# A change to a kernel

A Trainium2 kernel in raw Bass. Each change is traced through the code before it is run; then its result is given, and at the end why.

## The inputs

From the reference program:

~~~python
D_MODEL = 1024
BATCH = 1
SEQ = 512
DEPTH = 1
N_HEADS_A = D_MODEL // 128
HEAD_DIM_A = 64
A_QK_WIDTH = N_HEADS_A * 2 * HEAD_DIM_A
A_V_WIDTH = N_HEADS_A * 2 * HEAD_DIM_A
N_HEADS_B = D_MODEL // 128
DK_B = 128
DV_B = 128
B_QK_WIDTH = N_HEADS_B * DK_B
B_V_WIDTH = N_HEADS_B * DV_B
CONV_B = 4
CHUNK_B = 64
N_BRANCH = 2
D_FF = ((8 * D_MODEL // 3 + 127) // 128) * 128
CONV_FF = 3
D_PLE = 256
N_BUCKETS = 32
MAX_DISTANCE = 128
Q_BLOCK = 128
EPS = 1e-6
NEG_INF = -1e30
SPLITS = (A_QK_WIDTH, A_QK_WIDTH, A_V_WIDTH, B_QK_WIDTH, B_QK_WIDTH, B_V_WIDTH, B_V_WIDTH, N_HEADS_B, N_HEADS_B, N_BRANCH * D_MODEL)
D_IN = sum(SPLITS)
kernel_name = "hybrid_diffattn_gdn_convffn_block"
_drawn_inputs = setup_inputs
def setup_inputs(seed: int = 0) -> dict:
    key = jax.random.key(seed)
    ks = jax.random.split(key, 26)
    f32 = jnp.float32
    nrm = lambda k, shape, s: jax.random.normal(k, shape, f32) * s
    gain = lambda k, shape: 1.0 + 0.02 * jax.random.normal(k, shape, f32)
    dt = jnp.exp(jax.random.uniform(ks[10], (DEPTH, N_HEADS_B), f32, math.log(1e-3), math.log(1e-1)))
    return {
        "x": nrm(ks[0], (BATCH, SEQ, D_MODEL), 1.0),
        "p": nrm(ks[1], (DEPTH, BATCH, SEQ, D_PLE), 1.0),
        "w_in": nrm(ks[2], (DEPTH, D_MODEL, D_IN), D_MODEL ** -0.5),
        "attn_norm": gain(ks[3], (DEPTH, D_MODEL)),
        "qnorm_a": gain(ks[4], (DEPTH, HEAD_DIM_A)),
        "knorm_a": gain(ks[5], (DEPTH, HEAD_DIM_A)),
        "lam_a": nrm(ks[6], (DEPTH, 4, HEAD_DIM_A), 0.1),
        "subln_a": gain(ks[7], (DEPTH, 2 * HEAD_DIM_A)),
        "rel_bias": nrm(ks[8], (N_BUCKETS, N_HEADS_A), 0.3),
        "conv_b": nrm(ks[9], (DEPTH, CONV_B, 2 * B_QK_WIDTH + B_V_WIDTH), CONV_B ** -0.5),
        "a_log_b": jnp.log(jax.random.uniform(ks[11], (DEPTH, N_HEADS_B), f32, 1.0, 16.0)),
        "dt_bias_b": dt + jnp.log(-jnp.expm1(-dt)),
        "onorm_b": gain(ks[12], (DEPTH, DV_B)),
        "w_br_a": nrm(ks[13], (DEPTH, A_V_WIDTH, D_MODEL), A_V_WIDTH ** -0.5),
        "w_br_b": nrm(ks[14], (DEPTH, B_V_WIDTH, D_MODEL), B_V_WIDTH ** -0.5),
        "w_out": nrm(ks[15], (DEPTH, D_MODEL, D_MODEL), D_MODEL ** -0.5),
        "ffn_norm": gain(ks[16], (DEPTH, D_MODEL)),
        "w_up": nrm(ks[17], (DEPTH, D_MODEL, 2 * D_FF), D_MODEL ** -0.5),
        "conv_ff": nrm(ks[18], (DEPTH, CONV_FF, 2 * D_FF), CONV_FF ** -0.5),
        "conv_ff_bias": nrm(ks[19], (DEPTH, 2 * D_FF), 0.01),
        "w_down": nrm(ks[20], (DEPTH, D_FF, D_MODEL), D_FF ** -0.5),
        "ple_norm": gain(ks[21], (DEPTH, D_MODEL)),
        "w_ple_gate": nrm(ks[22], (DEPTH, D_MODEL, D_MODEL), D_MODEL ** -0.5),
        "w_ple_proj": nrm(ks[23], (DEPTH, D_PLE, D_MODEL), D_PLE ** -0.5),
    }
def setup_inputs(seed=0):
    import zlib
    import numpy as np
    out = dict(_drawn_inputs(seed))
    spreads = {}
    factors = {'attn_norm': 3.555,
     'qnorm_a': 7.974,
     'knorm_a': 6.906,
     'subln_a': 52.531,
     'onorm_b': 42.52,
     'ffn_norm': 12.279,
     'conv_ff_bias': 24.311,
     'ple_norm': 200.0,
     'rel_bias': 4.738,
     'p': 8.0,
     'w_ple_gate': 8.0,
     'w_ple_proj': 8.0}
    for name, (base, spread) in spreads.items():
        noise = np.random.default_rng([zlib.crc32(name.encode()), seed]).standard_normal(out[name].shape)
        drawn = base * np.exp(spread * noise) if base else spread * noise
        out[name] = __import__('jax').numpy.asarray(drawn.astype(out[name].dtype))
    for name, factor in factors.items():
        out[name] = (out[name] * factor).astype(out[name].dtype)
    return out
~~~

## The kernel

This version passes the check below. Parts that the changes do not touch are left out, as marked.

~~~python
import math
from contextlib import ExitStack
import numpy as np
import concourse.bass as bass
from concourse import mybir
F32 = mybir.dt.float32
F32R = mybir.dt.float32r
ALU = mybir.AluOpType
ACT = mybir.ActivationFunctionType
AX_X = mybir.AxisListType.X
P = 128
T = 512
NT = T // P
D = 1024
KD = D // P
H = 8
HEAD = 64
SUB = 32
# ... lines 19 to 25 stand in the diff
PLE = 256
KP = PLE // P
PIECE = 2
EPS = 1e-6
NEG = -1e30
LAM_INIT = 0.8 - 0.6 * math.exp(0.0)
COLS = {"qa": 0, "ka": D, "va": 2 * D, "qb": 3 * D, "kb": 4 * D, "vb": 5 * D, "zb": 6 * D,
        "ba": 7 * D, "g0": 7 * D + 16, "g1": 8 * D + 16}
C_ID, C_CUM, C_HALF, C_ONES, C_MASK = range(5)
C_PICK = 5 * P
C_HOT = C_PICK + 16
LINE = 384
CONST_COLS = C_HOT + LINE
PA_ATTN, PA_FFN, PA_PLE, PA_CONV, PA_QN, PA_KN, PA_SUB, PA_ON = 0, 8, 16, 24, 120, 121, 122, 123
PA_TAP = (128, 128 + 44, 256)
PA_FBIAS = 256 + 44
def constants():
    c = np.zeros((P, CONST_COLS), np.float32)
    j, i = np.meshgrid(np.arange(P), np.arange(P), indexing="ij")
    def put(n, a):
        c[:, n * P:(n + 1) * P] = a
    put(C_ID, j == i)
    put(C_CUM, j <= i)
    put(C_HALF, j // HEAD == i // HEAD)
    put(C_ONES, np.ones((P, P)))
    put(C_MASK, np.where(j <= i, 0.0, NEG))
    r = 255 - np.arange(LINE)[::-1]
    n = np.maximum(r, 0)
    big = 16 + (np.log(np.maximum(n, 1) / 16) / math.log(128 / 16) * 16).astype(np.int64)
    bucket = np.where(n < 16, n, np.minimum(big, 31))
    hot = np.zeros((33, LINE), np.float32)
    hot[np.where(r >= 0, bucket, 32), np.arange(LINE)] = 1.0
    hot[31] -= 1.0
    c[0:33, C_HOT:] = hot
    c[:, C_PICK:C_HOT] = np.arange(P)[:, None] % 16 == np.arange(16)[None, :]
    return c
class Chunk:
    def __init__(self, number, slot, arrival, bank, uses):
        self.number = number
        self.slot = slot
        self.arrival = arrival
        self.bank = bank
        self.uses = uses
class Segment:
    def __init__(self, stream, turns, slots, banks):
        self.first, self.turns, self.slots, self.banks = stream.count, turns, slots, banks
        self.slot0, self.bank0 = dict(stream.slot), dict(stream.bank)
        stream.count += turns * len(slots)
        for s in slots:
            stream.slot[s] = stream.slot.get(s, 0) + turns
        for b in banks:
            stream.bank[b] = stream.bank.get(b, 0) + turns
    def at(self, n, turn=0):
        turn, n = turn + n // len(self.slots), n % len(self.slots)
        s, b = self.slots[n], self.banks[n]
        return Chunk(turn * len(self.slots) + (self.first + n), s,
                     turn * self.slots.count(s) + (self.slot0.get(s, 0) + self.slots[:n].count(s) + 1),
                     b, turn * self.banks.count(b) + (self.bank0.get(b, 0) + self.banks[:n].count(b)))
FIRST = ("qa", "ka", "va")
TURN = ("qb", "vb", "qa", "ka", "va", "zb")
LATE = ("qb", "vb", "zb")
KEY_BANKS = (5, 6, 7)
HEAD_BANKS = (1, 0, 2)
AHEAD = {"qa": 2, "ka": 2, "va": 2, "qb": 1, "vb": 1, "zb": 1}
class Stream:
    def __init__(self):
        self.count, self.slot, self.bank = 0, {}, {3: 1}
        self.ba = Segment(self, 1, [0], [0])
        def heads(n):
            k = self.count - 1
            return Segment(self, 1, [(self.count + i) % 4 for i in range(n)], [HEAD_BANKS[(k + i) % 3] for i in range(n)])
        self.keys = heads(H)
        self.first = heads(len(FIRST))
        self.lead = heads(len(TURN))
        self.heads = [heads(len(TURN)) for _ in range(H - 2)]
# ... lines 101 to 107 stand in the diff
        for name, n in FFN_ORDER:
            if name == "up":
                self.up[n] = Segment(self, FFN_PARTS[n] // 2, slots, four)
            else:
                self.down[n] = Segment(self, KD // 4, slots, four)
        self.ple = Segment(self, KD // 2, slots, four)
FFN_PARTS = (8, 8, 6)
FFN_FIRST = (0, 8, 16)
FFN_ORDER = (("up", 0), ("up", 1), ("down", 0), ("up", 2), ("down", 1), ("down", 2))
FFN_HALF = (0, 1, 0)
def build(nc, x, p, w_in, attn_norm, qnorm_a, knorm_a, lam_a, subln_a, rel_bias, conv_b, a_log_b,
          dt_bias_b, onorm_b, w_br_a, w_br_b, w_out, ffn_norm, w_up, conv_ff, conv_ff_bias, w_down,
          ple_norm, w_ple_gate, w_ple_proj, consts, out):
    stream = Stream()
    ctx = ExitStack()
    with ctx:
        def sb(name, shape, dt=F32, stack=ctx):
            return stack.enter_context(nc.sbuf_tensor(name, shape, dt))
        sems = {}
        def sem(name):
            if name not in sems:
                sems[name] = ctx.enter_context(nc.semaphore(name))
            return sems[name]
        raw = [sb(f"w_raw{s}", [P, KD, P]) for s in range(4)]
        whi = [sb(f"w_hi{s}", [P, KD, P], F32R) for s in range(4)]
        wlo = [sb(f"w_lo{s}", [P, KD, P], F32R) for s in range(4)]
        hn_hi = sb("hn_hi", [P, KD, T], F32R)
        hn_lo = sb("hn_lo", [P, KD, T], F32R)
        sq = sb("sq", [P, C_HOT])
        pt = sb("pt", [P, 3 * P])
        sums_r = sb("sums_r", [P, 2, P], F32R)
        sm = sb("sm", [P, 64])
        def const(n):
            return sq[:, n * P:(n + 1) * P]
        ident, cum, half, ones, mask = map(const, range(5))
        pick = sq[:, C_PICK:C_HOT]
        LOW, UP = slice(0, HEAD), slice(HEAD, P)
        def strip(b):
            return slice(SUB * b, SUB * (b + 1))
        room = ExitStack()
        mx_hi = sb("mx_hi", [P, KD, T], F32R, room)
        mx_lo = sb("mx_lo", [P, KD, T], F32R, room)
        room.close()
        room = ExitStack()
        u0, u1, s0, tn, vr0, vr1 = (sb(n, [P, T], F32, room) for n in ("u0", "u1", "s0", "tn", "vr0", "vr1"))
        p_tok = sb("p_tok", [P, NT, PLE], F32, room)
# ... lines 154 to 262 left out
        high_ready, low_ready, product_ready = sem("w_high"), sem("w_low"), sem("product")
# ... lines 264 to 281 left out
        def _(sp):
            def load(c, w, col0, k=KD, row0=0):
                if not isinstance(c.number, int):
                    split = sp.to_reg(c.number - 3)
                    sp.wait_ge(sem("consts_in"), 16)
                    sp.wait_ge(low_ready, split)
                elif c.number > 3:
                    sp.wait_ge(low_ready, c.number - 3)
# ... lines 290 to 340 left out
            for h in range(H - 2):
                for n, name in enumerate(TURN):
                    if n == 2:
                        rows_of(h + 1)
                    load(stream.heads[h].at(n), w_in0, h * P + (COLS[name] + AHEAD[name] * P))
# ... lines 346 to 349 left out
            for seg, gate, branch in ((stream.mix_a, COLS["g0"], bra0), (stream.mix_b, COLS["g1"], brb0)):
# ... lines 351 to 382 left out
            with sp.Fori(0, KD - 1) as n:
                sp.wait_ge(sem("y_ready"), n + 1)
                sp.dma_start(out[0, :, bass.ds(n * P, P)].rearrange("(t p) c -> p t c", p=P),
                             y_tok[:, :, bass.ds(n * P, P)]).then_inc(sem("stored"), 16)
            for half_ in range(2):
                ts = slice(2 * half_, 2 * half_ + 2)
                sp.wait_ge(sem("y_ready"), KD + half_)
                sp.dma_start(out[0, half_ * T // 2:(half_ + 1) * T // 2, (KD - 1) * P:D].rearrange("(t p) c -> p t c", p=P),
                             y_tok[:, ts, (KD - 1) * P:D]).then_inc(sem("stored"), 16)
            sp.wait_ge(sem("stored"), 16 * (KD + 1))
        @block.gpsimd
        def _(pool):
            def split(c, k=KD):
                pool.wait_ge(high_ready, c.number + 1)
                for k0 in range(0, k, PIECE):
                    ks = slice(k0, min(k0 + PIECE, k))
                    ins = pool.tensor_tensor(wlo[c.slot][:, ks, :], raw[c.slot][:, ks, :],
                                             whi[c.slot][:, ks, :].bitcast(F32), ALU.subtract)
                ins.then_inc(low_ready, 1)
            def both(c):
                if isinstance(c.number, int):
                    come, multiplied = c.arrival * 16, c.number - 3
                else:
                    come, multiplied = pool.to_reg(c.arrival * 16), pool.to_reg(c.number - 3)
                    pool.wait_ge(sem("consts_in"), 16)
                pool.wait_ge(arrived[c.slot], come)
                if not isinstance(multiplied, int) or multiplied > 0:
                    pool.wait_ge(product_ready, multiplied)
                pool.tensor_copy(whi[c.slot][:, :, :], raw[c.slot][:, :, :]).then_inc(high_ready, 1)
                split(c)
            pool.memset(o_a[:, 1:H + 1, :], 0.0).then_inc(sem("xf_set"), 1)
            pool.wait_ge(arrived[0], 16)
            pool.tensor_copy(whi[0][:, :, 0:16], raw[0][:, :, 0:16]).then_inc(high_ready, 1)
            pool.wait_ge(high_ready, 1)
            pool.tensor_tensor(whi[0][:, :, 16:32], raw[0][:, :, 0:16], whi[0][:, :, 0:16].bitcast(F32),
                               ALU.subtract).then_inc(low_ready, 1)
            for n in range(H):
                both(stream.keys.at(n))
            for c in [stream.first.at(n) for n in range(len(FIRST))] + [stream.lead.at(n) for n in range(len(TURN))]:
                both(c)
            def query_scale(h):
                pool.wait_ge(sem("a_r"), h * 2 + 1)
                pool.wait_ge(sem("a_scores"), h * 4 + 1)
                pool.tensor_tensor(qa[:, :], qa_raw[:, :], sqr[0][:, :], ALU.mult).then_inc(sem("q_scaled"), 1)
            for h in range(H - 2):
                for n in range(len(TURN)):
# ... lines 429 to 437 stand in the diff
            for n in range(len(LATE)):
                both(stream.late.at(n))
                if n == 1:
                    query_scale(H - 1)
            for n in range(13):
                both(stream.mix_a.at(n))
            for n in range(13, 16):
                split(stream.mix_a.at(n))
            segments = [(stream.mix_b, [KD] * 4), (stream.out, [KD] * 4)]
            for name, part in FFN_ORDER:
                if name == "up":
                    segments.append((stream.up[part], [KD] * 4))
                else:
                    segments.append((stream.down[part], [FFN_PARTS[part]] * 4))
            segments.append((stream.ple, [KD, KP] * 2))
            for seg, ks in segments:
                with pool.Fori(0, seg.turns) as n:
                    for q in range(4):
                        split(seg.at(q, n), ks[q])
        @block.tensor
        def _(pe):
            for name in ("a_turned", "a_scores"):
                pe.sem_inc(sem(name), 1)
            def gemm(c, x_hi, x_lo, k=KD, x0=0, more=None, ready=None):
                pe.wait_ge(low_ready, c.number + 1)
                if not isinstance(c.uses, int) or c.uses > 0:
                    pe.wait_ge(bank_free[c.bank], c.uses)
                acc = bank[c.bank][:, :]
                for i in range(k):
                    if ready is not None:
                        pe.wait_ge(sem(ready[0]), ready[1] + i + 1)
                    for n, (w, xx) in enumerate(((whi, x_hi), (whi, x_lo), (wlo, x_hi))):
                        last = i == k - 1 and n == 2
                        mm = pe.matmul(acc, w[c.slot][:, i, :], xx[:, x0 + i, :],
                                       start=(i == 0 and n == 0), stop=last)
                    if i < k - 1:
                        yield
                if more is not None:
                    mm = more(acc)
                mm.then_inc(product_ready, 1)
                yield
            def run(*gens):
                for g in gens:
                    for _ in g:
                        pass
            class Fill:
                def __init__(self, *gens):
                    self.gens = list(gens)
                def step(self, n=1):
                    for _ in range(n):
                        while self.gens:
                            try:
                                next(self.gens[0])
                                break
                            except StopIteration:
                                self.gens.pop(0)
# ... lines 494 to 520 left out
            def gate_products(i):
                pe.wait_ge(low_ready, 1)
# ... lines 523 to 646 left out
            def pair_low(g):
                b = (5, 7)[g]
                pe.wait_ge(sem("turned_back"), 1)
                for n in range(HALF):
                    m = g * HALF + n
                    at = slice(n * SUB, (n + 1) * SUB)
                    pe.matmul(bank[b][strip(1), at], dd[strip(0), m, SUB:2 * SUB], dd[strip(0), m, 0:SUB],
                              start=True, stop=True)
                    mm = pe.matmul(bank[b][strip(3), at], dd[strip(2), m, SUB:2 * SUB], dd[strip(2), m, 0:SUB],
                                   start=True, stop=True)
                mm.then_inc(sem("inverse_u"), 1)
# ... lines 658 to 704 left out
            def lead_turn(at, fill):
                f = Fill(*fill)
                f.step(1)
                scores(0, 0)
                f.step(6)
                turn_w(0, 0)
                f.step(1)
                scores(0, 1)
                f.step(8)
                turn_w(0, 1)
                f.step(1)
                scores(0, 2)
                f.step(8)
                turn_w(0, 2)
                f.step(1)
                scores(0, 3)
                k_turn(0)
                f.step(8)
                qk_sum(1, 0, at("qa"))
                turn_w(0, 3)
                v_turn(0)
                f.step(2)
                attend(0)
                f.step(3)
                attention_sum(0)
                f.step(2)
                qk_sum(1, 1, at("ka"))
                f.rest()
            def turn(h, at, fill, attention=True, more_a=True, steps=STEPS):
                a = h + 1
                f = Fill(*fill)
                before, scan = steps
                if attention:
                    scores(a, 0)
                else:
                    pe.wait_ge(sem("oa_done"), H + 1)
                f.step(before[0])
                pe.wait_ge(sem("q_silu"), h + 1)
                if h > 0:
                    pe.wait_ge(sem("ob_scaled"), h)
                    pe.wait_ge(sem("ob_sq"), h)
                else:
                    pe.wait_ge(sem("k_copied"), 1)
                for t in range(NT):
                    s = slice(t * P, (t + 1) * P)
                    mm = pe.matmul(tiles(6)[:, t, :], key(h)[:, s], qb[:, s], start=True, stop=True)
# ... lines 751 to 763 stand in the diff
                if attention:
                    scores(a, 1)
                pe.wait_ge(sem("vb_ready"), h + 1)
                pe.wait_ge(sem("qk_read"), h + 1)
                for t in range(NT):
# ... lines 769 to 775 stand in the diff
                    f.step(3)
                else:
                    f.step(before[3])
                if attention:
                    turn_w(a, 1)
                f.step(before[4])
                if attention:
                    scores(a, 2)
                    k_turn(a)
                if h < 2:
                    half_low(h)
                elif h < H // 2:
                    halves(h)
                f.step(before[5])
                if attention:
                    turn_w(a, 2)
                if h == 0:
                    half_high(0)
                if h == 1:
                    halves(1)
                f.step(before[6])
                if attention:
                    scores(a, 3)
                f.step(before[7])
                if more_a:
                    qk_sum(h + 2, 0, at("qa"))
                pe.wait_ge(sem("xf_ready"), min(h + 1, H // 2))
                pe.wait_ge(sem("xf_set"), 3)
                pe.wait_ge(sem("turned_read"), h + 1)
                pe.matmul(tiles(7)[:, 0, :], xf[:, h * NT, :], vbt[:, 0, :], start=True, stop=True).then_inc(sem("v_mm"), 1)
                if attention:
                    turn_w(a, 3)
                    v_turn(a)
                for t in range(NT):
                    ts = slice(t * P, (t + 1) * P)
                    if t > 0:
                        pe.wait_ge(sem("state"), h * 3 + t)
                        pe.matmul(tiles(7)[:, t, :], key(h)[:, ts], state[:, :], start=True, stop=True).then_inc(sem("ks"), 1)
                        pe.matmul(bank[6][:, ts], state[:, :], qeg[:, t, :], start=True, stop=False, skip_group_check=True)
                        f.step(scan[t][2])
                        pe.wait_ge(sem("v_rest"), h * 3 + t)
                        pe.matmul(tiles(7)[:, t, :], xf[:, h * NT + t, :], vbt[:, t, :], start=True, stop=True).then_inc(sem("v_mm"), 1)
                    f.step(scan[t][0])
                    pe.wait_ge(sem("vnew"), h * NT + (t + 1))
                    if t == 0 and h > 0:
                        pe.wait_ge(sem("ob_sum_read"), h)
                    if t < NT - 1:
                        pe.matmul(bank[5][:, 0:P], kdec[:, t, :], us[:, t, :], start=True, stop=True).then_inc(sem("kv"), 1)
                    if t == 0 and attention:
# ... lines 825 to 829 left out
                    if t == 0 and attention:
                        attend(a)
                    if attention and t == (1 if halves_oa(a) else 2):
# ... lines 833 to 835 left out
                if attention:
# ... lines 837 to 843 left out
            for h in range(H - 2):
                turn(h, place(stream.heads[h], TURN), fill_of(stream.heads[h], TURN), steps=STEPS if h > 0 else STEPS_FIRST)
            turn(H - 2, place(stream.late, LATE), fill_of(stream.late, LATE) + [gemm(stream.mix_a.at(q, 0), hn_hi, hn_lo) for q in range(2)],
                 more_a=False, steps=STEPS_LATE)
# ... lines 848 to 854 left out
            f = turn(H - 1, None, fill, attention=False, more_a=False, steps=STEPS_LAST)
# ... lines 856 to 867 left out
            mix(stream.mix_b, 0, ob_hi, ob_lo, ready=("o_split", H))
            with pe.Fori(1, KD // 2) as n:
                mix(stream.mix_b, n, ob_hi, ob_lo)
# ... lines 871 to 934 left out
        def _(act):
# ... lines 936 to 946 left out
            def high(c):
                act.wait_ge(arrived[c.slot], c.arrival * 16)
                if not isinstance(c.number, int) or c.number > 3:
                    act.wait_ge(product_ready, c.number - 3)
                done(nc.scalar.activation(whi[c.slot][:, :, :], raw[c.slot][:, :, :], ACT.Copy), high_ready, c.number + 1)
# ... lines 952 to 982 left out
            def prep_qk(h, n, c):
                dst = (qa_raw, ka_raw)[n]
                act.wait_ge(product_ready, c.number + 1)
# ... lines 986 to 1005 left out
            def prep_v(h, c):
                act.wait_ge(product_ready, c.number + 1)
# ... lines 1008 to 1024 left out
            def softmax(h, i):
                w = (i + 1) * P
                act.wait_ge(sem("a_nmax"), h * 4 + (i + 1))
                act.wait_ge(sem("a_turned"), h * 4 + i + 1)
                for j in range(2):
                    done(nc.scalar.activation(pr[j][:, 0:w], bank[3 + j][:, 0:w], ACT.Exp,
                                              bias=ast[:, 2 + j:3 + j], scale=-1.0, accum_out=ast[:, 4 + j:5 + j]),
                         "a_exp", h * 8 + (2 * i + j + 1) + 1)
            def keep_w(h, i):
                act.wait_ge(sem("a_turned"), h * 4 + (i + 1) + 1)
                done(nc.scalar.activation(wT[:, 0:i + 1, i * P:(i + 1) * P], tiles(3)[:, 0:i + 1, :], ACT.Copy),
                     "a_wT", h * 4 + (i + 1))
# ... lines 1037 to 1039 left out
            def first_tap(h, n, c):
                act.wait_ge(product_ready, c.number + 1)
# ... lines 1042 to 1063 left out
            def gate_z(h, c):
                s = silu[1][:, :]
                act.wait_ge(product_ready, c.number + 1)
# ... lines 1067 to 1153 left out
                act.wait_ge(sem("oa_sum"), h + 1)
                rsqrt(pr[1][:, :], bank[4][:, :], 1.0 / P, "oa_r", h + 1)
            def pair_copy(g):
                b = (5, 7)[g]
                act.wait_ge(sem("inverse_u"), g + 1)
                m = slice(g * ROWS // 2, (g + 1) * ROWS // 2)
                nc.scalar.activation(dd[strip(1), m, 0:SUB], groups(b, SUB)[strip(1), :, :], ACT.Copy)
                done(nc.scalar.activation(dd[strip(3), m, 0:SUB], groups(b, SUB)[strip(3), :, :], ACT.Copy), "inverse_ui", g + 1)
            def half_copy(g):
                b = (5, 7)[g % 2]
                act.wait_ge(sem("inverse_u"), g + 3)
                done(nc.scalar.activation(lt6[UP, 8 * g:8 * g + 8, :], groups(b, HEAD)[UP, :, :], ACT.Copy), "inverse_ui", g + 3)
            def lead_turn(at):
                softmax(0, 0)
                keep_w(0, 0)
                first_tap(0, 0, at("qb"))
                softmax(0, 1)
                keep_w(0, 1)
                first_tap(0, 2, at("vb"))
                head_exps(0)
                softmax(0, 2)
                silu_exp(0, 0)
                keep_w(0, 2)
                k_copy(0)
                prep_qk(1, 0, at("qa"))
                softmax(0, 3)
                silu_exp(0, 2)
                keep_w(0, 3)
                v_copy(0)
                prep_r(1, 0, at("qa"))
                first_decay()
                attention_square(0)
                prep_qk(1, 1, at("ka"))
                square_q(0)
                attention_root(0)
                prep_r(1, 1, at("ka"))
                prep_v(1, at("va"))
            def high_a(chunks):
                for k in chunks:
                    act.wait_ge(sem("oa_done"), k + 2)
                    done(nc.scalar.activation(oa_hi[:, k, :], o_a[:, k, :], ACT.Copy), "o_high", k + 1)
            def turn(h, at, gate_at, attention=True, more_a=True):
                a = h + 1
                if not attention:
                    high_a(range(H - 1, H))
                if attention:
# ... lines 1200 to 1215 stand in the diff
                    keep_w(a, 1)
                    if h == 0:
                        place_columns()
                    silu_exp(a, 0)
                    if h < 2:
                        half_copy(h)
                    elif h < H // 2:
                        if h + 1 < H // 2:
                            half_copy(h + 1)
                        half_take(h)
                    softmax(a, 2)
                    first_tap(a, 2, at("vb"))
                    head_exps(a)
                    keep_w(a, 2)
                    if h == 1:
                        half_copy(2)
                    if h < 2:
                        half_take(h)
                    k_copy(a)
                    if more_a:
                        prep_qk(h + 2, 0, at("qa"))
                    square_q(a)
                    softmax(a, 3)
                    silu_exp(a, 2)
                    keep_w(a, 3)
                    v_copy(a)
                    if more_a:
                        prep_r(h + 2, 0, at("qa"))
                    if not more_a:
                        high_a(range(2))
                    attention_square(a)
                    if more_a:
                        prep_qk(h + 2, 1, at("ka"))
                    decay_exp(a)
                    if not more_a:
                        high_a(range(2, 4))
                    attention_root(a)
                    if not more_a:
                        high_a(range(4, H - 1))
                else:
                    gate_a(0)
                    gate_a(1)
                if more_a:
                    prep_r(h + 2, 1, at("ka"))
                act.wait_ge(sem("ob_mm"), h + 1)
                if h > 0:
# ... lines 1262 to 1267 left out
                if not attention:
                    gate_a(2)
                    gate_a(3)
            def gate_a(n):
                c, g = stream.mix_a.at(n % 2, n // 2), sqr[n % 2][:, :]
                act.wait_ge(product_ready, c.number + 1)
# ... lines 1274 to 1302 left out
            places = [place(stream.lead, TURN)] + [place(stream.heads[h], TURN) for h in range(H - 2)] + [place(stream.late, LATE)]
# ... lines 1304 to 1307 left out
            turn(H - 1, None, places[H - 1], attention=False, more_a=False)
            ob_r(H - 1)
            def mix(seg, n, made, used, ahead, own=2):
                for q in range(2):
                    c = seg.at(q, n)
                    act.wait_ge(product_ready, c.number + 1)
# ... lines 1314 to 1318 left out
                if own == 0:
                    act.wait_ge(low_ready, seg.at(5, n).number)
# ... lines 1321 to 1330 left out
            with act.Fori(0, KD // 2) as n:
                mix(stream.mix_b, n, "gb_made", "gb_used", 2)
# ... lines 1333 to 1395 left out
        def _(dve):
# ... lines 1397 to 1532 left out
            def lower(h):
                b, d, m = KEY_BANKS[h % 3], decs[h % 2], slice(h * NT, (h + 1) * NT)
                dve.wait_ge(sem("kk"), h + 1)
                dve.wait_ge(sem("key_dec"), h + 1)
                V.tensor_tensor(lt6[LOW, m, :], tiles(b)[LOW, :, UP], d[LOW, :, UP], ALU.mult)
                V.tensor_tensor(dd[LOW, m, :], tiles(b)[LOW, :, LOW], d[LOW, :, LOW], ALU.mult)
                done(V.tensor_tensor(dd[UP, m, :], tiles(b)[UP, :, UP], d[UP, :, UP], ALU.mult), "lower", h + 1)
            def wide(t):
                return t[:, :, :].rearrange("p i j -> p (i j)")
            def gather():
                dve.wait_ge(sem("diagonals"), H)
                link(V.transpose(li[:, :, :], dd[:, :, 0:SUB].rearrange("p n i -> p i n")))
                done(V.transpose(ksum[:, :], wide(li)[:, 0:SUB * SUB:SUB + 1]), "k_sums", 1)
            def scale_rows():
                dve.wait_ge(sem("k_root"), 1)
                link(V.tensor_tensor(kz[:, :].rearrange("p (h t) -> p h t", t=NT), kz[:, :].rearrange("p (h t) -> p h t", t=NT),
                                     gates[:, G_BETA, :, :].rearrange("p t h -> p h t"), ALU.mult))
                link(V.transpose(kzb[:, :], kz[:, :]))
                V.tensor_copy(wide(xs)[:, 0:SUB * SUB:SUB + 1], kzb[:, :])
                link(V.tensor_tensor(li[:, :, :], li[:, :, :], kzb[:, :].unsqueeze(2).to_broadcast([P, SUB, SUB]), ALU.mult))
            def substitute(j0, j1):
                for j in range(j0, j1):
                    n, w = SUB - 1 - j, j + 1
                    part = prod[:, 0:n * w].rearrange("p (i c) -> p i c", c=w)
                    link(V.tensor_tensor(part, li[:, w:SUB, j:w].to_broadcast([P, n, w]),
                                         xs[:, j:w, 0:w].to_broadcast([P, n, w]), ALU.mult))
                    link(V.tensor_tensor(xs[:, w:SUB, 0:w], xs[:, w:SUB, 0:w], part, ALU.subtract))
            def turn_back():
                dve.wait_ge(sem("xf_set"), 1)
                done(V.transpose(dd[:, :, 0:SUB].rearrange("p n c -> p c n"), xs[:, :, :].rearrange("p i c -> p c i")),
                     "turned_back", 1)
            def turn_again():
                done(V.transpose(li[:, :, :].rearrange("p n i -> p i n"), xs[:, :, :]), "turned_back", 2)
            def pair_turn(g):
                m = slice(g * ROWS // 2, (g + 1) * ROWS // 2)
                dve.wait_ge(sem("placed"), 3 + g)
                done(V.transpose(xf[strip(1), m, HEAD:HEAD + SUB], xf[strip(0), m, SUB:2 * SUB]), "pairs", g + 1)
            def first_mask():
                dve.wait_ge(sem("dec"), 1)
                link(V.tensor_tensor(dec[:, :, :], dec[:, :, :], cum.unsqueeze(1).to_broadcast([P, NT, P]), ALU.mult))
            def finish_ob(h):
                dve.wait_ge(sem("ob_r"), h + 1)
                done(V.tensor_tensor(dyn(o_b, h), dyn(o_b, h), sqo[:, :], ALU.mult), "ob_done", h + 2)
            def attention_scale(h):
                dve.wait_ge(sem("oa_r"), h + 1)
                done(V.scalar_tensor_tensor(out=dyn(o_a, h),
# ... lines 1579 to 1590 stand in the diff
                steps(conv(0, 0, at("qb")))
                maxima(0, 2)
                substitute(10, 12)
                combine(0, 2)
                steps(conv(0, 2, at("vb")))
                maxima(0, 3)
                steps(finish_silu(0, 0))
                substitute(12, 13)
                combine(0, 3)
                substitute(13, 20)
                prep(1, 0)
                substitute(20, 27)
                steps(finish_silu(0, 2))
                attention_scale(0)
# ... lines 1605 to 1611 stand in the diff
                     "kb_read", h + 1)
            def turn(h, at, attention=True, more_a=True):
                a = h + 1
# ... lines 1615 to 1630 stand in the diff
                    key_decays(h)
                if attention:
# ... lines 1633 to 1640 stand in the diff
                if attention:
                    combine(a, 1)
                    if h == 0:
                        pair_turn(0)
                        pair_turn(1)
                        key_decays(h)
                    steps(conv(a, 0, at("qb")))
                    maxima(a, 2)
                    steps(finish_silu(a, 0))
                    combine(a, 2)
                    steps(conv(a, 2, at("vb")))
                    maxima(a, 3)
                    if more_a:
                        low_qk(h + 2, 0)
                    combine(a, 3)
                    finish_z(h)
                else:
                    finish_ob(h - 1)
                    finish_z(h)
                side = []
                if attention:
                    side = finish_silu(a, 2)
                    if not more_a:
                        side += [lambda k=k: low_a((k,)) for k in range(NT - 1)]
                else:
                    side = [lambda: None] + [lambda q=q: mix_a(q, stream.mix_a.at(2 + q), sqr[q]) for q in range(2)]
                if more_a:
                    side += [lambda: low_oa(a), lambda: low_qk(h + 2, 1)]
                dve.wait_ge(sem("v_mm"), h * NT + 1)
                done(V.tensor_copy(us[:, 0, :], tiles(7)[:, 0, :]), "vnew", h * NT + 1)
                for t in range(NT):
                    if t > 0:
                        dve.wait_ge(sem("ks"), h * 3 + t)
                        done(V.scalar_tensor_tensor(out=vbt[:, t, :], in0=tiles(7)[:, t, :],
                                                    scalar=gates[:, G_EXP, t, h:h + 1], in1=vbt[:, t, :],
                                                    op0=ALU.mult, op1=ALU.subtract), "v_rest", h * 3 + t)
                        dve.wait_ge(sem("v_mm"), h * NT + t + 1)
                        done(V.tensor_scalar(us[:, t, :], tiles(7)[:, t, :], -1.0, None, ALU.mult), "vnew", h * NT + t + 1)
                    if side:
                        side.pop(0)()
                    if t < NT - 1:
                        dve.wait_ge(sem("kv"), h * 3 + (t + 1))
                        if t == 0:
                            done(V.tensor_copy(state[:, :], bank[5][:, 0:P]), "state", h * 3 + 1)
                            if attention:
                                decay(a)
# ... lines 1687 to 1690 left out
                if attention:
# ... lines 1692 to 1699 left out
                if attention and not more_a:
                    low_a(range(NT - 1, 5))
# ... lines 1702 to 1704 left out
            def low_a(chunks):
                dve.wait_ge(sem("a_out"), H)
                for k in chunks:
                    dve.wait_ge(sem("o_high"), k + 1)
                    done(V.tensor_tensor(oa_lo[:, k, :], o_a[:, k, :], oa_hi[:, k, :].bitcast(F32), ALU.subtract),
                         "o_split", k + 1)
            def mix_a(n, c, gate):
                dve.wait_ge(sem("ga_made"), n + 1)
                dve.wait_ge(product_ready, c.number + 1)
# ... lines 1714 to 1718 left out
            dve.wait_ge(product_ready, c.number + 1)
# ... lines 1720 to 1759 left out
            for h in range(H - 2):
                turn(h, place(stream.heads[h], TURN))
            turn(H - 2, place(stream.late, LATE), more_a=False)
            turn(H - 1, None, attention=False, more_a=False)
# ... lines 1764 to 1774 left out
            def mix_b_turn(n):
                for q in range(2):
                    c, k = stream.mix_b.at(2 + q, n), n * 2 + q
                    dve.wait_ge(sem("gb_made"), n * 2 + (q + 1))
                    dve.wait_ge(product_ready, c.number + 1)
# ... lines 1780 to 1801 left out
            for n in range(KD):
# ... lines 1803 to 1807 left out
                dve.wait_ge(product_ready, c.number + 1)
# ... lines 1809 to 1824 left out
            def up_pair(part, pair):
                f = FFN_FIRST[part] + pair
                def scaled(q, v):
                    c = stream.up[part].at(2 * pair + q)
                    dve.wait_ge(product_ready, c.number + 1)
# ... lines 1830 to 1847 left out
            for name, part in FFN_ORDER:
# ... lines 1849 to 1859 left out
                else:
                    def down_turn(n, part=part):
                        for q in range(4):
                            c = stream.down[part].at(q, n)
                            dve.wait_ge(product_ready, c.number + 1)
# ... lines 1865 to 1870 left out
                    else:
                        for k in range(KD):
                            c = stream.down[part].at(k)
                            dve.wait_ge(product_ready, c.number + 1)
# ... lines 1875 to 1880 left out
            def gated(n, q):
                k = n * 2 + q
                g, c = stream.ple.at(2 * q, n), stream.ple.at(2 * q + 1, n)
                dve.wait_ge(product_ready, g.number + 1)
# ... lines 1885 to 1891 left out
                dve.wait_ge(product_ready, c.number + 1)
# ... lines 1893 to 1932 left out
~~~

## The check

Each version is built for the chip and then run in the instruction-level simulator with its race detector on. The run must end, and the outputs must be finite and agree with the reference within bounds. A version can fail by a data race, a semaphore race, a deadlock, NaN or inf, wrong values, a read of memory that it has not written, or a refusal by the build. The simulator fills memory that was never written with NaN and refuses most reads of bytes that still belong to an earlier tile.

## Change 1, to the kernel above

~~~diff
--- before.py
+++ after.py
@@ -19,7 +19,7 @@
 ROWS = 4 * H
 STEPS = ((2, 3, 1, 8, 1, 8, 1, 9), ((1, 1), (1, 1, 1), (1, 1, 1), (1, 1, 1)))
 STEPS_FIRST = ((2, 4, 1, 9, 1, 8, 1, 8), ((1, 1), (1, 1, 1), (1, 1, 1), (1, 1, 1)))
-STEPS_LATE = ((2, 3, 1, 7, 1, 8, 1, 8), ((0, 0), (1, 1, 1), (1, 1, 1), (1, 1, 1)))
+STEPS_LATE = ((2, 3, 1, 8, 1, 8, 1, 7), ((0, 0), (1, 1, 1), (1, 1, 1), (1, 1, 1)))
 STEPS_LAST = ((2, 3, 2, 7, 1, 5, 1, 3), ((1, 1), (2, 2, 2), (2, 2, 2), (2, 2, 2)))
 FF = 2816
 KF = FF // P
@@ -101,7 +101,7 @@
         self.late = heads(len(LATE))
         slots, four = [(self.count + i) % 4 for i in range(4)], [0, 1, 2, 3]
         self.mix_a = Segment(self, KD // 2, slots, [2, 1, 3, 0])
-        self.mix_b = Segment(self, KD // 2, slots, four)
+        self.mix_b = Segment(self, KD // 2, slots, [1, 2, 0, 3])
         self.out = Segment(self, KD // 4, slots, four)
         self.up = [None] * 3
         self.down = [None] * 3
@@ -429,9 +429,9 @@
                     both(stream.heads[h].at(n))
                     if h > 0 and n == 1:
                         query_scale(h + 1)
-                    if h == 0 and n == 0:
+                    if h == 0 and n == 2:
                         pool.wait_ge(sem("turned_back"), 2)
-                        pool.wait_ge(low_ready, stream.heads[0].at(0).number + 1)
+                        pool.wait_ge(low_ready, stream.heads[0].at(2).number + 1)
                         for b in range(2):
                             pool.tensor_copy(xf[strip(b), :, strip(b)], li[strip(b), :, :]).then_inc(sem("xf_set"), 1)
                             pool.wait_ge(sem("xf_set"), b + 2)
@@ -751,13 +751,9 @@
                 mm.then_inc(sem("qk"), 1)
                 if h > 0 and not halves_ob(h - 1):
                     ob_sum(h - 1)
-                f.step(before[1] - 1 if h == 0 else before[1])
+                f.step(before[1])
                 if h > 0 and halves_ob(h - 1):
                     ob_sum(h - 1)
-                if h == 0:
-                    pair_low(0)
-                    f.step(1)
-                    pair_low(1)
                 if attention:
                     turn_w(a, 0)
                 f.step(before[2])
@@ -769,7 +765,10 @@
                     mm = pe.transpose(tiles(6)[:, t, :], vb[:, t * P:(t + 1) * P], ident)
                 mm.then_inc(sem("vb_T"), 1)
                 if h == 0:
-                    f.step(before[3] - 5)
+                    pair_low(0)
+                    f.step(1)
+                    pair_low(1)
+                    f.step(before[3] - 6)
                     pair_high(0)
                     f.step(2)
                     pair_high(1)
@@ -1200,16 +1199,17 @@
                     softmax(a, 0)
                 if h == 0:
                     place_rows()
+                if attention:
+                    keep_w(a, 0)
+                if h == 0:
                     pair_copy(0)
                     pair_copy(1)
-                if attention:
-                    keep_w(a, 0)
                 if h > 0:
                     ob_r(h - 1)
                 gate_z(h, gate_at("zb"))
                 if attention:
+                    softmax(a, 1)
                     first_tap(a, 0, at("qb"))
-                    softmax(a, 1)
                     if h == 0:
                         pair_sign(0)
                         pair_sign(1)
@@ -1579,12 +1579,13 @@
                                             in0=bank[3][:, :], scalar=gsub, in1=pr[1][:, :],
                                             op0=ALU.mult, op1=ALU.mult), "oa_done", h + 2)
             def lead_turn(at):
-                substitute(0, 5)
+                substitute(0, 1)
                 prep(0, 1)
+                substitute(1, 3)
                 maxima(0, 0)
-                substitute(5, 7)
+                substitute(3, 6)
                 combine(0, 0)
-                substitute(7, 8)
+                substitute(6, 8)
                 maxima(0, 1)
                 substitute(8, 10)
                 combine(0, 1)
@@ -1605,7 +1606,6 @@
                 first_mask()
                 prep(1, 1)
                 substitute(27, 31)
-                turn_back()
             def key_decays(h):
                 dve.wait_ge(sem("k_copied"), h + 1)
                 done(V.tensor_tensor(kdec[:, :, :], kT[:, :, :], gcols(G_KD, h).to_broadcast([P, NT, P]), ALU.mult),
@@ -1615,16 +1615,20 @@
                 if attention:
                     maxima(a, 0)
                 if h == 0:
-                    turn_again()
+                    turn_back()
                 if h > 0 and halves_ob(h - 1):
                     low_ob(h - 1)
                 if attention:
                     combine(a, 0)
+                if h == 0:
+                    turn_again()
+                else:
+                    low_a(range(5, 7))
                 dve.wait_ge(sem("qk"), h + 1)
                 dve.wait_ge(sem("dec"), h + 1)
                 done(V.tensor_tensor(flat(at_), bank[6][:, :], flat(dec), ALU.mult), "qk_read", h + 1)
                 if not attention:
-                    low_a(range(5, 7))
+                    low_a(range(7, H))
                 dve.wait_ge(sem("eg"), h + 1)
                 done(V.tensor_tensor(flat(qeg), qb[:, :], flat(eg), ALU.mult), "qeg", h + 1)
                 if h > 0:
@@ -1633,8 +1637,6 @@
                     maxima(a, 1)
                     if h > 0:
                         finish_ob(h - 1)
-                else:
-                    low_a(range(7, H))
                 dve.wait_ge(sem("vb_T"), h + 1)
                 done(V.tensor_tensor(vbt[:, :, :], tiles(6), kroot[:, h * NT:(h + 1) * NT].unsqueeze(2).to_broadcast([P, NT, P]),
                                      ALU.mult), "turned_read", h + 1)
~~~

### Trace

1. The hunks in order.
 - `STEPS_LATE`: fill counts for turn 6; entries 3 and 7 change from 7, 8 to 8, 7.
 - `mix_b` banks: `four` becomes `[1, 2, 0, 3]`.
 - Pool: the copies of `li` into `xf` (`xf_set`) move from after chunk n=0 to after n=2 of `heads[0]`.
 - PE: `pair_low(0/1)` (banks 5 and 7, `inverse_u`) moves from before `turn_w(a, 0)` to after the `vb` transposes; fill steps are adjusted.
 - ACT: `keep_w(a, 0)` goes ahead of `pair_copy`, and `softmax(a, 1)` ahead of `first_tap(a, 0, ...)`.
 - DVE `lead_turn`: the `substitute` ranges are redistributed and `turn_back()` is removed.
 - DVE `turn`: `turn_back()` comes after `maxima(a, 0)`; `turn_again()` comes after `combine(a, 0)`, with an `else` arm `low_a(range(5, 7))`; `low_a(range(7, H))` moves to after `qk_read`.

2. `STEPS_LATE`. The old `before` sum is 2+3+1+7+1+8+1+8 = 31 and the new one is 2+3+1+8+1+8+1+7 = 31. The chunks finish by the same total, with one step moved earlier. `Fill.step` only advances generators whose waits are attached, so data order is kept. Slots and banks do not change here.

3. `mix_b` banks. `Segment` counts each bank once per turn, and `bank0` carries earlier uses. `[1, 2, 0, 3]` still holds each of 0..3 once, so after 4 turns every bank's count rises by 4, as before. `gemm` uses `bank_free[c.bank]` with `c.uses`, and the printed consumers take `c` from `at`. The bodies that read the bank are left out, so no more can be said of this hunk.

4. Pool move. Can the copies now wait for something behind them? They wait for `turned_back` 2 and for `low_ready` of chunk n=2, which Pool itself has just issued. `both(at(2))` needs the product of the chunk three earlier, the last of `lead`, which PE finishes in `f.rest()` of `lead_turn`. DVE reaches `turn_again` once `maxima(1, 0)` and `combine(1, 0)` are done. PE needs `xf_set` 3 only before the first `v_mm`. No cycle arises from these lines. The data in `li` is also ordered: `turned_back` 2 is attached to the transpose that writes it.

5. Substitution ranges. The new sequence is 0-1, 1-3, 3-6, 6-8, 8-10, then 10-12, 12-13, 13-20, 20-27, 27-31. All 31 columns are covered once and in order. The `link` calls order each pair of instructions on this queue. `turn_back` reads `xs` after the last of them, still on DVE, behind `maxima(1, 0)`.

6. `pair_low` at h=0. It waits for `turned_back` 1, then reads `dd[strip(0), m, 0:SUB]`, written by `turn_back`, and `SUB:2*SUB`, written by `lower`. Just before it PE has waited for `qk_read` 1, which DVE issues after both `turn_back` and `turn_again`. Does DVE wait for PE's `pair_low` before `qk_read`? It waits for `qk` and `dec` there; `qk` was issued earlier on PE. Bank 5 is next written by `kv` and bank 7 by `v_mm`, both later on PE. The fill in turn 0 is `before[1]` = 4 against the old 3+1, and 1+(9-6) = 4 against the old 9-5 = 4. The totals match.

7. ACT order at h=0. `keep_w(1, 0)` waits for `a_turned` from `turn_w(1, 0)`, now issued by PE before `pair_low`. `pair_copy` then waits for `inverse_u` 1 and 2. PE's `vb_ready` wait lies between. The head-0 `vb` work was prepared in `lead_turn` (`conv(0, 2, ...)`, `finish_silu(0, 2)`), so `vb_ready` 1 does not need `pair_copy`. `softmax(1, 1)` then waits for `a_nmax` from `maxima(1, 1)`, whose scores PE issues before the `vb` transposes. Turn 0 shows no cycle in the printed lines. The bodies of `place_rows` and `pair_sign` are left out.

8. DVE `turn`, the new arm:
 `if h == 0: turn_again()` / `else: low_a(range(5, 7))`.
 The `else` belongs to `h == 0`, not to `attention`. It runs for h = 1, 2, ..., 7. The old code ran `low_a(range(5, 7))` only under `if not attention`, that is h=7. Can h=1 get through?

9. Trace of h=1. `low_a` begins `dve.wait_ge(sem("a_out"), H)`, a wait for 8. For k=5 it then waits `sem("o_high") >= 6`. The only printed source of `o_high` is ACT's `high_a`: `act.wait_ge(sem("oa_done"), k + 2)` then `done(..., "o_high", k + 1)`. Its calls are under `if not more_a` in turn 6 (ranges 0-2, 2-4, 4-7) and in turn 7. For k=5 ACT needs `oa_done >= 7`.

10. Who supplies `oa_done` 7? DVE's own `attention_scale(h)` ends with `"oa_done", h + 2`, so 7 is `attention_scale(5)`. At the start of turn 1 DVE has scaled head 0 in `lead_turn` and at most head 1 in turn 0, so `oa_done` is at most 3. `attention_scale(5)` belongs to turn 4, behind the blocked wait on the same in-order queue. The Trainium skill's PSUM page states that the VectorE queue is strict FIFO, so nothing later slips past.

11. Could ACT supply `o_high` regardless? In turn 1 ACT reaches `softmax(2, 1)`, which waits for `a_nmax` 10. `maxima(2, 1)` stands in DVE's turn 1 after the new `low_a`. ACT therefore never gets to turn 6. PE in turn 1 waits for `qk_read >= 2`, also behind `low_a`. `a_out` 8 needs head 7's attention, likewise unreachable. All arms of the cycle close on DVE's `low_a(range(5, 7))` in turn 1.

12. The last trip, h=7, would be sound: `low_a(range(5, 7))` and then `low_a(range(7, H))` match the `o_high` order 6, 7, 8. The middle trips h=2..6 would stick just as h=1 does.

13. Weighing. The moves in turn 0 keep the ordering that the printed lines show, though some bodies are unseen. The arm in step 8 blocks on every schedule at h=1, before any mix or FFN code runs, with DVE waiting on increments that depend on its own later instructions. The forecast is a hang.

Verdict before the run: it deadlocks (chance of passing: 2 in 100).

### Result

The version deadlocked.

~~~text
DeadlockException: Deadlock detected!
simulate(): machine quiescent with 30 timeline(s) still parked — deadlock:
  core 0 I-152: parked on SemWait { wait: SyncWait { sync_type: semaphore, id: 127, ant_name: Some("rows_read"), wait_mode: sem_ge_imm, wait_value: Some(3), wait_reg: None }, receive_overhead_ns: 0 }
  core 0 I-2711: parked on SemWait { wait: SyncWait { sync_type: semaphore, id: 172, ant_name: Some("qk_read"), wait_mode: sem_ge_imm, wait_value: Some(2), wait_reg: None }, receive_overhead_ns: 29 }
  core 0 I-6876: parked on SemWait { wait: SyncWait { sync_type: semaphore, id: 224, ant_name: Some("a_nmax"), wait_mode: sem_ge_imm, wait_value: Some(10), wait_reg: None }, receive_overhead_ns: 4 }
  core 0 I-926: parked on SemWait { wait: SyncWait { sync_type: semaphore, id: 106, ant_name: Some("product"), wait_mode: sem_ge_imm, wait_value: Some(25), wait_reg: None }, receive_overhead_ns: 35 }
[cut]
~~~

## Trying a fix

Steps 8 to 11 found it. The parked waits `qk_read` 2 and `a_nmax` 10 are the h=1 waits of PE and ACT behind DVE's `low_a(range(5, 7))`; DVE's own entry is likely in the cut part. The arm must run only without attention.

~~~diff
--- before.py
+++ after.py
@@ -1623,5 +1623,5 @@
                 if h == 0:
                     turn_again()
-                else:
+                elif not attention:
                     low_a(range(5, 7))
                 dve.wait_ge(sem("qk"), h + 1)
~~~

Turns 1 to 6 now issue no `low_a(range(5, 7))` there. Turn 7 issues it once, after `attention_scale(7)` and with `o_high` supplied by ACT's turns 6 and 7, so chunks 5, 6, 7 stay in order. The run already got through turn 0. What remains untested is the new `mix_b` bank order, whose readers are left out, and the late fill counts; both keep their totals, so a pass is likely. Chance of passing: 86 in 100.

The patched version passed the check.

The run confirms that the hang is gone and that no further fault shows in the simulator; the patched version was not run on a chip. The patch cures the fault and adds no order: `low_a(range(5, 7))` stays before DVE's `qk` wait in turn 7, and nothing of the change is given up. The printed code shows no other place to mend. The list of what remained untested before this run was too short: the first run had also not reached turn 7, where `low_a(range(5, 7))` now stands before DVE's `qk` wait, nor passed `softmax(a, 1)` ahead of `first_tap` in turns 1 to 6. The bank order, the fill counts and the moves were not tested alone.

## Why change 1 failed

An engine cannot wait for what its own later instructions enable. The rule rests on the code's in-order waits and on the Trainium skill's PSUM page, which makes VectorE's queue strict FIFO. Before the change `if not attention` kept `low_a(range(5, 7))` to h=7, after the work that feeds `a_out` and `o_high`. A chip would hang too.

The trace in hindsight. The forecast of a hang was right, and steps 8 to 11 decided it.

Step 4 is false in "the product of the chunk three earlier, the last of `lead`". `heads[0].at(2)` is chunk 20 and waits `product` 17, which is chunk 16's product, four earlier and the last but one of `lead` (12 to 17). The conclusion stands.

Step 6 is too short in "Bank 5 is next written by `kv` and bank 7 by `v_mm`". In turn 0 `pair_high` and `half_low(0)` stand between `pair_low` and those matmuls, and ACT's `half_copy(0)` waits `inverse_u` 3 and reads bank 5, so bank 5 is written again before `kv` (likely by `half_low(0)`, whose body is left out). This does not touch the hang at h=1.

Step 10's later `attention_scale` calls and the sources of `a_out` stand on left-out lines. Step 3 left the readers of `mix_b`'s banks open. The patched version keeps those banks, the moved `pair_low`, the ACT order and the Pool placement after n=2, and it passed, so the simulator accepts them together.

To carry over. When a diff hangs an `else` on a different `if`, list the loop trips that now take it, and check that each wait inside can be met before that engine's later instructions run.
